# A change to a kernel

A Trainium2 kernel in raw Bass for eight cores. Each change is traced through the code before it is run; then its result is given, and at the end why.

## The inputs

From the reference program:

~~~python
D_MODEL = 1024
BATCH = 8
SEQ = 8192
DEPTH = 1
DEC_BATCH = 2
DEC_SEQ = 8192
PAST_LEN = 128
GRID_W = 64
N_HEADS = 8
HEAD_DIM = 64
D_ATTN = N_HEADS * HEAD_DIM
D_CONV = 512
CONV_W = 3
WIN_ROWS_MAX = 8
WIN_COLS = 16
COL_BLOCK = 16
KEY_COL_BLOCK = COL_BLOCK + WIN_COLS
N_COL_BLOCKS = GRID_W // COL_BLOCK
N_BRANCHES = 2
D_IN_PROJ = 3 * D_ATTN + 3 * D_CONV + N_BRANCHES * D_MODEL
D_FF = ((8 * D_MODEL + 3 * 256 - 1) // (3 * 256)) * 256
RMS_EPS = 1e-6
NEG_INF = -1e30
kernel_name = "hybrid_natten_shortconv_encoder"
def setup_inputs(seed: int = 0) -> dict:
    key = jax.random.key(seed)
    ks = jax.random.split(key, 16)
    f32 = jnp.float32
    n = lambda k, shape, s: jax.random.normal(k, shape, f32) * s
    return {
        "x_prompt": n(ks[0], (BATCH, SEQ, D_MODEL), 1.0),
        "x_sample": n(ks[1], (DEC_BATCH, DEC_SEQ, D_MODEL), 1.0),
        "norm_mix_g": 1.0 + n(ks[2], (DEPTH, D_MODEL), 0.02),
        "w_in": n(ks[3], (DEPTH, D_MODEL, D_IN_PROJ), D_MODEL ** -0.5),
        "b_gate": n(ks[4], (DEPTH, N_BRANCHES * D_MODEL), 0.02),
        "rpb": n(ks[5], (DEPTH, N_HEADS, 2 * WIN_ROWS_MAX - 1, 2 * WIN_COLS - 1), 0.5),
        "conv_w": n(ks[6], (DEPTH, CONV_W, D_CONV), CONV_W ** -0.5),
        "w_attn_branch": n(ks[7], (DEPTH, D_ATTN, D_MODEL), D_ATTN ** -0.5),
        "w_conv_branch": n(ks[8], (DEPTH, D_CONV, D_MODEL), D_CONV ** -0.5),
        "w_out": n(ks[9], (DEPTH, D_MODEL, D_MODEL), D_MODEL ** -0.5),
        "norm_ffn_g": 1.0 + n(ks[10], (DEPTH, D_MODEL), 0.02),
        "w_ffn_in": n(ks[11], (DEPTH, D_MODEL, 2 * D_FF), D_MODEL ** -0.5),
        "w_ffn_down": n(ks[12], (DEPTH, D_FF, D_MODEL), D_FF ** -0.5),
        "norm_final_g": 1.0 + n(ks[13], (D_MODEL,), 0.02),
    }
~~~

## The kernel

This version passes the check below. Parts that the changes do not touch are left out, as marked.

~~~python
import math
import numpy as np
from contextlib import ExitStack
import concourse.bass as bass
import concourse.mybir as mybir
from concourse.bass_utils import run_bass_kernel_spmd
F32 = mybir.dt.float32
BF16 = mybir.dt.bfloat16
AF = mybir.ActivationFunctionType
ALU = mybir.AluOpType
D = 1024
DA = 512
DC = 512
DFF = 2816
NH = 8
GW = 64
NCORES = 8
EPS = 1e-6
NEG = -30000.0
NSLOT = 5
class Res:
    __slots__ = ("name", "w", "r")
    def __init__(self, name):
        self.name = name
        self.w = None
        self.r = {}
class Op:
    __slots__ = ("eng", "fn", "deps", "key", "val", "need", "dma")
class Sched:
    ENGS = ("sp", "pe", "act", "dve", "pool")
    def __init__(self):
        self.q = {e: [] for e in self.ENGS}
        self.dma_cnt = {}
    def op(self, eng, fn, R=(), W=(), dma=None):
        o = Op()
        o.eng, o.fn, o.dma = eng, fn, dma
        o.need = dma is not None
        o.key = dma if dma is not None else eng
        o.val = 0
        if dma is not None:
            self.dma_cnt[dma] = self.dma_cnt.get(dma, 0) + 1
            o.val = 16 * self.dma_cnt[dma]
        deps = {}
        def add(d, raw):
            if d is None or d is o:
                return
            if d.dma is None and o.dma is None and d.eng == eng:
                if eng == "pe" or not raw:
                    return
            deps[id(d)] = d
        for r in R:
            add(r.w, True)
        for r in W:
            add(r.w, False)
            for x in r.r.values():
                add(x, False)
        o.deps = list(deps.values())
        for d in o.deps:
            d.need = True
        for r in R:
            r.r[eng if dma is None else ("d", id(o))] = o
        for r in W:
            r.w = o
            r.r = {}
        self.q[eng].append(o)
        return o
    def barrier_op(self, eng, deps):
        o = Op()
        o.eng, o.fn, o.dma, o.need, o.key, o.val = eng, None, None, False, eng, 0
        o.deps = list(deps)
        for d in o.deps:
            d.need = True
        self.q[eng].append(o)
        return o
    def finalize(self):
        for e in self.ENGS:
            c = 0
            for o in self.q[e]:
                if o.dma is None and o.need and o.fn is not None:
                    c += 1
                    o.val = c
    def emit(self, eng, handle, sems):
        waited = {}
        for o in self.q[eng]:
            for d in o.deps:
                if waited.get(d.key, 0) < d.val:
                    handle.wait_ge(sems[d.key], d.val)
                    waited[d.key] = d.val
            if o.fn is None:
                continue
            ins = o.fn(handle)
            if o.need:
                ins.then_inc(sems[o.key], 16 if o.dma is not None else 1)
def chunk_masks(NB, RS, total_rows):
    RC = NB * 8
    out = {}
    for b in range(1, NB + 1):
        for i in range(4):
            for o in range(-3, 4):
                some = np.zeros((2, 2), bool)
                every = np.ones((2, 2), bool)
                for core in range(NCORES):
                    r0 = core * RC + 8 * (b - 1) + 2 * i
                    for qr in range(2):
                        r = (r0 + qr) % RS
                        seq = (r0 + qr) // RS
                        rs = min(max(r - 4, 0), RS - 8)
                        for kr in range(2):
                            kx = r0 + 2 * o + kr
                            ok = 0 <= kx < total_rows and kx // RS == seq and rs <= kx % RS < rs + 8
                            some[qr, kr] |= ok
                            every[qr, kr] &= ok
                out[b, i, o] = (some, every)
    return out
def bias_columns(masks):
    out = {}
    for (b, i, o), (some, every) in masks.items():
        if some.any() and not every.all():
            for qr in range(2):
                if some[qr].any() or some[0].any():
                    out[b, i, o, qr] = len(out)
    return out
def slots_of(i):
    ol = [-2, -1, 0, 1, 2]
    if i == 0:
        ol = ol + [3]
    if i == 3:
        ol = [-3] + ol
    return sorted(ol)
def build_program(NB, RS, total_rows):
    nc = bass.Bass("TRN2", target_bir_lowering=False)
    NBT = NB + 2
    S = Sched()
    masks = chunk_masks(NB, RS, total_rows)
    bcol = bias_columns(masks)
    def din(name, shape, dt=F32):
        return nc.dram_tensor(name, list(shape), dt, kind="ExternalInput").ap()
# ... lines 138 to 154 left out
    y_d = nc.dram_tensor("y", [NB * 512, D], F32, kind="ExternalOutput").ap()
    s_win = nc.dram_tensor("s_win", [10, 128, 8, 512], BF16).ap()
    s_wbr = nc.dram_tensor("s_wbr", [2, 128, 8, 512], BF16).ap()
    s_wout = nc.dram_tensor("s_wout", [2, 128, 8, 512], BF16).ap()
    s_wfi = nc.dram_tensor("s_wfi", [11, 128, 8, 2, 256], BF16).ap()
    s_wfd = nc.dram_tensor("s_wfd", [2, 128, 22, 512], BF16).ap()
    s_x1 = nc.dram_tensor("s_x1", [4, 128, D], F32).ap()
    es = ExitStack()
    with es:
        def sb(name, shape, dt):
            return es.enter_context(nc.sbuf_tensor("sb_" + name, list(shape), dt))
# ... lines 166 to 196 left out
        NXN = 4
        xntm = [sb(f"xntm{i}", [128, D], BF16) for i in range(NXN)]
        xntmR = [Res(f"xntm{i}") for i in range(NXN)]
        xw = sb("xw", [128, 4, D], F32)
        xwR = [Res(f"xw{i}") for i in range(4)]
        qT = sb("qT", [128, 4, 2, 512], BF16)
        qTR = Res("qT")
        NTMP = 4
# ... lines 205 to 224 left out
        NST = 8
# ... lines 226 to 229 left out
        ps = es.enter_context(nc.psum_tensor("ps", [128, 4096], F32))
        bankR = [Res(f"bank{i}") for i in range(8)]
        def bank(k):
            return ps[:, k * 512:(k + 1) * 512]
        def bank_bf(k):
            return ps[:, k * 512:(k + 1) * 512].bitcast(BF16)
        SB0, PV0 = 4, 6
        cnt = {"mm": 0, "tp": 0, "st": 0, "tmp": 0, "xn": 0, "pe": 0, "at": 0}
        def turn(what, n):
            k = cnt[what] % n
            cnt[what] += 1
            return k
        def next_mm():
            return turn("mm", 4)
        def cload(dst, src, key, res):
            S.op("sp", lambda e, d=dst, s=src: e.dma_start(out=d, in_=s), W=[res], dma=key)
        def const_loads():
            for n, (dst, src) in enumerate(((rbias, rb_d), (bg16, bg16_d), (cw, cw_d), (cm, cm_d), (cvt, cv_d))):
                cload(dst[:, :], src, f"c{n}", partR[n])
            cload(gffn[:, :], gffn_d, "c5", gainR["ffn"])
            cload(gfin[:, :], gfin_d, "c6", gainR["fin"])
        partR = [Res(f"part{n}") for n in range(5)]
        def memsets():
            S.op("dve", lambda e: e.memset(negh[:, :], -0.5), W=[neghR])
            S.op("dve", lambda e: e.memset(pH[:, :], 0.0), W=[pHR])
            for i in range(3):
                S.op("dve", lambda e, i=i: e.memset(vv[i][:, :, :, 64:65], 1.0), W=vR[i])
            S.op("dve", lambda e: e.memset(qT[:, :, :, :], 0.0), W=[qTR])
        def const_work():
            cm3 = cm[:, :].rearrange("p (b t) -> p b t", t=2)
            for c in range(4):
                S.op("dve", lambda e, c=c: e.tensor_scalar(out=w0m[:, c, :], in0=cm3[:, :, 0], scalar1=cw[:, c * 3:c * 3 + 1],
                                                            scalar2=None, op0=ALU.mult), R=partR, W=[constR])
                S.op("dve", lambda e, c=c: e.tensor_scalar(out=w2m[:, c, :], in0=cm3[:, :, 1], scalar1=cw[:, c * 3 + 2:c * 3 + 3],
                                                            scalar2=None, op0=ALU.mult), R=partR, W=[constR])
            S.op("dve", lambda e: e.tensor_scalar(out=bg16[:, :], in0=bg16[:, :], scalar1=0.5, scalar2=None, op0=ALU.mult),
                 R=partR, W=[constR])
        wgR = {}
        def cast(gk, dst, src):
            if gk not in wgR:
                wgR[gk] = Res("wg")
            S.op("pool", lambda e: e.dma_start(out=dst, in_=src), W=[wgR[gk]], dma="wg_" + "_".join(str(x) for x in gk))
        def kp(ap):
            return ap.rearrange("(k p) w -> p k w", p=128)
        def cast_group(gk):
# ... lines 275 to 277 left out
            elif gk[0] == "win":
                g = gk[1]
                dst = s_win[g].rearrange("p k (u w) -> p k u w", u=2)
                for u in range(2):
                    c0 = 3072 + u * 1024 + (g - 6) * 256
                    cast(gk, dst[:, :, u, :], kp(w_in_d[:, c0:c0 + 256]))
            elif gk[0] == "wbr":
                for u, wd in ((0, w_ab_d), (1, w_cb_d)):
# ... lines 286 to 288 left out
            elif gk[0] == "wfi":
                for u in range(2):
                    c0 = u * DFF + gk[1] * 256
                    cast(gk, s_wfi[gk[1]][:, :, u, :], kp(w_fi_d[:, c0:c0 + 256]))
            else:
                k0, k1 = KC0[gk[1]][gk[3]], KC0[gk[1]][gk[3] + 1]
                cast(gk, s_wfd[gk[2]][:, k0:k1, :], kp(w_fd_d[k0 * 128:k1 * 128, gk[2] * 512:(gk[2] + 1) * 512]))
        er5 = er[:, :, :].rearrange("p o (h r q) -> p o h r q", h=NH, r=2)
        def er_stage(h):
            if h < 2:
                return mx[:, 4 * h:4 * h + 4, :], [r for c in range(4 * h, 4 * h + 4) for r in mxR[c]]
            if h < 5:
                return zT[h - 2][:, :, :], [zTR[h - 2]]
            return ((aT[:, :, :], aTR), (cT[:, :, :], cTR), (hT[:, 8:12, :], hTR[8:12]))[h - 5]
        def er_head(h):
            buf, res = er_stage(h)
            eg = buf.rearrange("p a b -> p (a b)").bitcast(F32)[:, 0:960].rearrange("p (d q) -> p d q", d=15)
            def load():
                S.op("sp", lambda e: e.dma_start(out=eg, in_=rpbx_d[:, h, :, :]), W=res, dma=f"egh{h}")
            def work():
                S.op("act", lambda e: e.activation(out=eg, in_=eg, func=AF.Exp), R=res, W=res)
                for qr in range(2):
                    for kr in range(2):
                        d0 = 1 + kr - qr
                        p0, p1 = kr * 64, kr * 64 + 64
                        S.op("dve", lambda e, qr=qr, p0=p0, p1=p1, d0=d0: e.tensor_tensor(
                            out=er5[p0:p1, :, h, qr, :], in0=eg[p0:p1, d0:d0 + 13:2, :],
                            in1=cvt[p0:p1, :].unsqueeze(1).to_broadcast([64, 7, 64]), op=ALU.mult),
                            R=res + [partR[4]], W=[erR])
# ... lines 318 to 320 left out
        KVW = [("win", 1), ("win", 2), ("win", 3), ("win", 5)]
        def w_ffn():
            out = []
            for ph in range(2):
                out += [("wfi", ph * NG0 + gi) for gi in range((NG0, NG1)[ph])]
                out += [("wfd", ph, n, s) for n in range(2) for s in range(2)]
            return out
        def w_mixer(b):
            out = [("win", 4), ("wbr", 0), ("win", 6), ("win", 7), ("wbr", 1), ("win", 8), ("win", 9)]
            if 1 < b < NB:
                out += [("win", 0)]
            out += [("wout", 0), ("wout", 1)]
            if 1 < b < NB:
                out += KVW
            return out
        wseq = [("win", 1), ("win", 2), ("win", 0), ("win", 3), ("win", 5)] + [("win", 0)] + KVW + w_mixer(1)
        for b in range(2, NB + 1):
            wseq = wseq + w_mixer(b) + w_ffn()
        wseq = wseq + w_ffn()
        first_use = list(dict.fromkeys(wseq))
        def group_src(gk):
            if gk[0] == "win":
                return s_win[gk[1]].rearrange("p k w -> p (k w)")
            if gk[0] == "wbr":
                return s_wbr[gk[1]].rearrange("p k w -> p (k w)")
            if gk[0] == "wout":
                return s_wout[gk[1]].rearrange("p k w -> p (k w)")
            if gk[0] == "wfi":
                return s_wfi[gk[1]].rearrange("p k u w -> p (k u w)")
            k0, k1 = KC0[gk[1]][gk[3]], KC0[gk[1]][gk[3] + 1]
            return s_wfd[gk[2]][:, k0:k1, :].rearrange("p k w -> p (k w)")
        wstate = {"use": 0, "load": 0, "cast": 0, "cap": 1}
        def cast_upto(n):
            while wstate["cast"] < min(n, len(first_use)):
                cast_group(first_use[wstate["cast"]])
                wstate["cast"] += 1
        def casts_at(u):
            early = (4, 5, 6, 8, 8, 11, 11, 12, 12, 13)
            return early[u] if u < len(early) else 14 + (u - len(early)) * 3 // 4
        def wfill(upto):
            while wstate["load"] < min(upto, len(wseq), wstate["cap"]):
                li = wstate["load"]
                sl = li % NSLOT
                src = group_src(wseq[li])
                cast_upto(first_use.index(wseq[li]) + 1)
                S.op("sp", lambda e, sl=sl, src=src: e.dma_start(out=ring[sl][:, 0:src.shape[1]], in_=src),
                     R=[wgR[wseq[li]]], W=[ringR[sl]], dma=f"ring{sl}")
                wstate["load"] += 1
        def wnext(expect, keep=0):
            cast_upto(casts_at(wstate["use"]))
            u = wstate["use"]
            assert wseq[u] == expect, (wseq[u], expect)
            wfill(u - keep + NSLOT)
            wstate["use"] += 1
            return ring[u % NSLOT], ringR[u % NSLOT]
        waiting = []
        def later(n, fn):
            waiting.append([n, fn])
        def tick():
            due = [w for w in waiting if w[0] <= 1]
            waiting[:] = [[w[0] - 1, w[1]] for w in waiting if w[0] > 1]
            for _, fn in due:
                fn()
        def mm_group(out_ap, bankres, pairs, start=True, stop=True):
            n = len(pairs)
            for k, (l, r, rs) in enumerate(pairs):
                S.op("pe", lambda e, l=l, r=r, k=k: e.matmul(out_ap, l, r, start=(start and k == 0), stop=(stop and k == n - 1),
                                                             skip_group_check=not (start and stop)),
                     R=rs, W=[bankres])
        casting = {"on": True}
        def side_engine():
            return "dve" if casting["on"] else "pool"
        def rstd_of(src_ap, srcR, junk_ap, junkR):
            k = turn("st", NST)
            S.op("act", lambda e: e.activation(out=junk_ap, in_=src_ap, func=AF.Square, accum_out=st[:, k, 0:1]),
                 R=[srcR], W=[junkR, stR[k]])
            S.op("pool", lambda e: e.tensor_scalar(out=st[:, k, 1:2], in0=st[:, k, 0:1], scalar1=1.0 / D, scalar2=EPS,
                                                   op0=ALU.mult, op1=ALU.add), R=[stR[k]], W=[stR[k]])
            S.op("pool", lambda e: e.tensor_tensor(out=st[:, k, 2:3], in0=st[:, k, 1:2], in1=negh[:, 0:1], op=ALU.pow),
                 R=[stR[k], neghR], W=[stR[k]])
            return k
        def norm_tile(src_ap, srcR, gain, gR, lag=2):
            xi = turn("xn", NXN)
            k = rstd_of(src_ap, srcR, xntm[xi][:, :], xntmR[xi])
            def scale():
                S.op("dve", lambda e: e.scalar_tensor_tensor(out=xntm[xi][:, :], in0=src_ap, scalar=st[:, k, 2:3],
                                                             in1=gain[:, :], op0=ALU.mult, op1=ALU.mult),
                     R=[srcR, stR[k], gR], W=[xntmR[xi]])
            if lag:
                later(lag, scale)
            else:
                scale()
            return xi
        def transpose_to(src_tm, srcR, nchunk, dst_ap, dstRs):
            tb = SB0 + turn("tp", 2)
            pb = bank_bf(tb)
            for c in range(nchunk):
                S.op("pe", lambda e, c=c: e.transpose(pb[:, c * 128:(c + 1) * 128], src_tm[:, c * 128:(c + 1) * 128],
                                                      ident[:, :]), R=[srcR, identR], W=[bankR[tb]])
            src3 = pb[:, 0:nchunk * 128].rearrange("p (c t) -> p c t", c=nchunk)
            S.op("dve", lambda e: e.tensor_copy(out=dst_ap, in_=src3), R=[bankR[tb]], W=dstRs)
        xn_of = {}
        def xb(b):
            return (hT, xnT0R) if b == 0 or (b == 3 and guest["on"]) else (xnT[b % 2], xnTR[b % 2])
        def move_in():
            S.op("sp", lambda e: e.dma_start(out=xnT[1][:, :, :], in_=hT[:, 0:8, :]), R=xnT0R, W=xnTR[1], dma="mv")
            guest["on"] = False
        guest = {"on": True}
        def at_of(b):
            return (hT[:, 8:12, :], aT2R) if b == 2 else (aT, aTR)
        aT2R = [Res(f"aT2_{i}") for i in range(4)]
        def pre_load(b, i):
            tok0 = (b * 4 + i) * 128
            q, key = ("sp", "xinh") if casting["on"] else ("pool", "xin")
            S.op(q, lambda e: e.dma_start(out=xin[:, :], in_=x_d[tok0:tok0 + 128, :]), W=[xinR], dma=key)
        def pre_norm(b, i, lag=2):
            xn_of[b, i] = norm_tile(xin[:, :], xinR, gmix, gainR["mix"], lag)
        def pre_tr(b, i):
            xi = xn_of[b, i]
            transpose_to(xntm[xi], xntmR[xi], 8, xb(b)[0][:, 0:8, i * 128:(i + 1) * 128], [xb(b)[1][i]])
        def proj(w3, wr, c, b, t0=0, t1=512):
            bk = next_mm()
            xt, xr = xb(b)
            xr = xr[t0 // 128:(t1 + 127) // 128]
            mm_group(bank(bk)[:, 0:t1 - t0], bankR[bk],
                     [(w3[:, kc, c * 128:(c + 1) * 128], xt[:, kc, t0:t1], [wr] + xr) for kc in range(8)])
            return bk
        def w8(t):
            return t[:, :].rearrange("p (k w) -> p k w", k=8)
        def span_of(b):
            if b == 0:
                return (256, 512), (448, 512)
            if b == NBT - 1:
                return (0, 256), (0, 64)
            return (0, 512), (0, 512)
        def kv_units(blocks):
            ws = {}
            units = []
            def k_unit(b, hc, first):
                ks = b % 3
                t0, t1 = span_of(b)[0]
                if first:
                    ws["k"] = wnext(("win", 1))
                wt, wr = ws["k"]
                bk = proj(w8(wt), wr, hc, b, t0, t1)
                S.op("act", lambda e: e.activation(out=kT[ks][:, hc, t0:t1], in_=bank(bk)[:, 0:t1 - t0], func=AF.Copy),
                     R=[bankR[bk]], W=[kTR[ks]])
            def v_unit(b, i, first):
                ks = b % 3
                xt, xr = xb(b)
                if first:
                    ws["v"] = wnext(("win", 2))
                wt, wr = ws["v"]
                w3 = w8(wt)
                bk = next_mm()
                mm_group(bank(bk), bankR[bk], [(xt[:, kc, i * 128:(i + 1) * 128], w3[:, kc, :], [wr, xr[i]])
                                               for kc in range(8)])
                S.op("dve", lambda e: e.tensor_copy(out=vv[ks][:, i, :, 0:64], in_=bank(bk).rearrange("p (h d) -> p h d", h=NH)),
                     R=[bankR[bk]], W=[vR[ks][i]])
            for b in blocks:
                t0, t1 = span_of(b)[0]
                for hc in range(4):
                    units.append((8 * (t1 - t0) / 512, lambda b=b, hc=hc: k_unit(b, hc, b == blocks[0] and hc == 0)))
            for b in blocks:
                t0, t1 = span_of(b)[0]
                for i in range(t0 // 128, t1 // 128):
                    units.append((8, lambda b=b, i=i, f=(b == blocks[0] and i == t0 // 128): v_unit(b, i, f)))
            return units
        def z_units(blocks):
            ws = {}
            units = []
            def u_unit(b, c, first):
                z0, z1 = span_of(b)[1]
                if first:
                    ws["u"] = wnext(("win", 3))
                    ws["c"] = wnext(("win", 5), keep=1)
                us = turn("tmp", NTMP)
                ws["us"] = us
                bk = proj(w8(ws["u"][0]), ws["u"][1], c, b, z0, z1)
                S.op("act", lambda e: e.activation(out=tmp[us][:, 0:z1 - z0], in_=bank(bk)[:, 0:z1 - z0], func=AF.Copy),
                     R=[bankR[bk]], W=[tmpR[us]])
            def c_unit(b, c):
                ks = b % 3
                z0, z1 = span_of(b)[1]
                us = ws["us"]
                bk = proj(w8(ws["c"][0]), ws["c"][1], c, b, z0, z1)
                S.op("dve", lambda e: e.tensor_tensor(out=zT[ks][:, c, z0:z1], in0=bank(bk)[:, 0:z1 - z0],
                                                      in1=tmp[us][:, 0:z1 - z0], op=ALU.mult),
                     R=[bankR[bk], tmpR[us]], W=[zTR[ks]])
            for c in range(4):
                for b in blocks:
                    w = 8 * (span_of(b)[1][1] - span_of(b)[1][0]) / 512
                    units.append((w, lambda b=b, c=c: u_unit(b, c, b == blocks[0] and c == 0)))
                    units.append((w, lambda b=b, c=c: c_unit(b, c)))
            return units
        def q_units(b):
            ws = {}
            def unit(hc):
                if hc == 0:
                    ws["q"] = wnext(("win", 0))
                bk = proj(w8(ws["q"][0]), ws["q"][1], hc, b)
                for hh in range(2):
                    S.op("act", lambda e, hh=hh: e.activation(
                        out=qT[hh * 64:hh * 64 + 64, hc, hh, :], in_=bank(bk)[hh * 64:hh * 64 + 64, :], func=AF.Copy, scale=0.125),
                        R=[bankR[bk]], W=[qTR])
            return [(8, lambda hc=hc: unit(hc)) for hc in range(4)]
        def conv_parts(b, c):
            ks = b % 3
            zp, zn = (b - 1) % 3, (b + 1) % 3
            def one():
                S.op("dve", lambda e: e.tensor_scalar(out=cvo[:, :], in0=zT[ks][:, c, :],
                                                      scalar1=cw[:, c * 3 + 1:c * 3 + 2], scalar2=None, op0=ALU.mult),
                     R=[zTR[ks], constR, cvoR], W=[cvoR])
                S.op("dve", lambda e: e.scalar_tensor_tensor(out=cvo[:, 1:512], in0=zT[ks][:, c, 0:511],
                                                             scalar=cw[:, c * 3:c * 3 + 1], in1=cvo[:, 1:512],
                                                             op0=ALU.mult, op1=ALU.add),
                     R=[zTR[ks], constR, cvoR], W=[cvoR])
            def two():
                S.op("dve", lambda e: e.scalar_tensor_tensor(out=cvo[:, 0:1], in0=zT[zp][:, c, 511:512],
                                                             scalar=w0m[:, c, b:b + 1], in1=cvo[:, 0:1],
                                                             op0=ALU.mult, op1=ALU.add),
                     R=[zTR[zp], constR, cvoR], W=[cvoR])
                S.op("dve", lambda e: e.scalar_tensor_tensor(out=cvo[:, 511:512], in0=zT[zn][:, c, 0:1],
                                                             scalar=w2m[:, c, b:b + 1], in1=cvo[:, 511:512],
                                                             op0=ALU.mult, op1=ALU.add),
                     R=[zTR[zn], constR, cvoR], W=[cvoR])
            def three():
                S.op("dve", lambda e: e.scalar_tensor_tensor(out=cT[:, c, 0:511], in0=zT[ks][:, c, 1:512],
                                                             scalar=cw[:, c * 3 + 2:c * 3 + 3], in1=cvo[:, 0:511],
                                                             op0=ALU.mult, op1=ALU.add),
                     R=[zTR[ks], constR, cvoR], W=[cTR[c]])
                S.op("dve", lambda e: e.tensor_copy(out=cT[:, c, 511:512], in_=cvo[:, 511:512]), R=[cvoR], W=[cTR[c], cvoR])
            return [one, two, three]
        def bg_units(b):
            ws = {}
            def unit(c):
                if c == 0:
                    ws["g"] = wnext(("win", 4))
                bk = proj(w8(ws["g"][0]), ws["g"][1], c, b)
                S.op("dve", lambda e: e.tensor_tensor(out=cT[:, c, :], in0=bank(bk), in1=cT[:, c, :], op=ALU.mult),
                     R=[bankR[bk], cTR[c]], W=[cTR[c]])
            return [(8, lambda c=c: unit(c)) for c in range(4)]
        def attn_chunks(b, tiles=range(4)):
            sides = []
            for i in tiles:
# ... lines 566 to 570 left out
                for m, (s_, o, some, every) in enumerate(olist):
                    sides.append(attn_side(b, i, s_, o, some, every, m == 0, m == len(olist) - 1))
                    if m == 0 and i > 0:
                        sides.append(attn_tr(b, i - 1))
            return sides + ([(lambda: None, None), attn_tr(b, 3)] if 3 in tiles else [])
        def attn_side(b, i, s_, o, some, every, first, last):
            g2 = 4 * b + i + o
# ... lines 578 to 580 left out
            def pre():
                rows = [0, 1] if some[0].any() else [1]
                q0 = i * 128 + (0 if 0 in rows else 64)
                nq = 64 * len(rows)
                for hc in range(4):
                    bk = SB0 + hc // 2
                    oap = bank(bk).rearrange("p (a g q) -> p a g q", a=2, g=2)[:, hc % 2, :, 128 - nq:128]
                    S.op("pe", lambda e, hc=hc, oap=oap: e.matmul(
                        oap, kT[k2][:, hc, i2 * 128:(i2 + 1) * 128], qT[:, hc, :, q0:q0 + nq], start=(hc % 2 == 0), stop=True,
                        skip_group_check=True),
                        R=[kTR[k2], qTR], W=[bankR[bk]])
                sbk = [bankR[SB0], bankR[SB0 + 1]]
                ps8 = ps[:, SB0 * 512:SB0 * 512 + 1024]
                pb = turn("pe", 2)
                ph = 64 if half else 128
                if len(rows) == 2 and every.all():
                    S.op("act", lambda e: e.activation(out=pexp[pb][:, :], in_=ps8, func=AF.Exp), R=sbk, W=[pexpR[pb]])
                else:
                    pe4 = pexp[pb][:, :].rearrange("p (h r q) -> p h r q", h=NH, r=2)
                    ps4 = ps8.rearrange("p (h r q) -> p h r q", h=NH, r=2)
                    for qr in rows:
                        col = bcol[b, i, o, qr]
                        S.op("act", lambda e, qr=qr, col=col: e.activation(
                            out=pe4[0:ph, :, qr, :], in_=ps4[0:ph, :, qr, :], func=AF.Exp, bias=rbias[0:ph, col:col + 1]),
                            R=sbk + [constR], W=[pexpR[pb]])
                if half:
                    v4 = [t.rearrange("p (h r q) -> p h r q", h=NH, r=2)[0:64, :, 1, :]
                          for t in (pH[:, :], pexp[pb][:, :], er[:, o + 3, :])]
                    S.op("dve", lambda e: e.tensor_tensor(out=v4[0], in0=v4[1], in1=v4[2], op=ALU.mult),
                         R=[pexpR[pb], erR], W=[pHR])
                    held["p"] = (pH, pHR)
                else:
                    S.op("dve", lambda e: e.tensor_tensor(out=pT[pb][:, :], in0=pexp[pb][:, :], in1=er[:, o + 3, :], op=ALU.mult),
                         R=[pexpR[pb], erR], W=[pTR[pb]])
                    held["p"] = (pT[pb], pTR[pb])
            def post():
                p, pR = held["p"]
                for h in range(NH):
                    bk = PV0 + h // 4
                    oap = bank(bk)[:, (h % 4) * 65:(h % 4) * 65 + 65]
                    S.op("pe", lambda e, oap=oap, h=h: e.matmul(
                        oap, p[:, h * 128:(h + 1) * 128], vv[k2][:, i2, h, :], start=(first and h % 4 == 0), stop=last,
                        skip_group_check=True),
                        R=[pR, vR[k2][i2]], W=[bankR[bk]])
                if last:
# ... lines 626 to 629 left out
                    S.op("dve", lambda e: e.reciprocal(out=rden[ri][:, :].rearrange("p (b h) -> p b h", b=2), in_=pv4[:, :, :, 64]),
                         R=pvR, W=[rdenR[ri]])
                    for hb in range(2):
                        S.op("dve", lambda e, hb=hb: e.tensor_tensor(
                            out=atm[ri][:, hb * 256:(hb + 1) * 256].rearrange("p (h d) -> p h d", h=4),
                            in0=pv4[:, hb, :, 0:64],
                            in1=rden[ri][:, hb * 4:(hb + 1) * 4].unsqueeze(2).to_broadcast([128, 4, 64]), op=ALU.mult),
                            R=pvR + [rdenR[ri]], W=[atmR[ri]])
            return pre, post
        def attn_tr(b, i):
            def pre():
                at, atR = at_of(b)
                transpose_to(atm[i % 2], atmR[i % 2], 4, at[:, :, i * 128:(i + 1) * 128], [atR[i]])
            return pre, None
        def merge_units(b):
            xs = b % 2
            ws = {}
            units = []
            def g_unit(c, u):
                kq, j = c // 2, c % 2
                if u == 0 and c % 4 == 0:
                    ws["br"] = wnext(("wbr", c // 4))
                if u == 0 and j == 0:
                    ws["g"] = wnext(("win", 6 + kq), keep=1 + kq % 2)
                wt, wr = ws["g"]
                wg = wt[:, :].rearrange("p (k u j w) -> p k j u w", k=8, j=2, u=2)
                gs = turn("tmp", NTMP)
                ws["t", u] = gs
                bk = next_mm()
                mm_group(bank(bk), bankR[bk], [(wg[:, kc, j, u, :], xnT[xs][:, kc, :], [wr] + xnTR[xs]) for kc in range(8)])
                S.op("act", lambda e: e.activation(out=tmp[gs][:, :], in_=bank(bk), func=AF.Tanh, scale=0.5,
                                                   bias=bg16[:, 8 * u + c:8 * u + c + 1]),
                     R=[bankR[bk], constR], W=[tmpR[gs]])
            def b_unit(c, u):
                wt, wr = ws["br"]
                w3 = w8(wt)
                cc = c % 4
                gs = ws["t", u]
                bk = next_mm()
                if u == 0:
                    at, atR = at_of(b)
                    prs = [(w3[:, kc, cc * 128:(cc + 1) * 128], at[:, kc, :], [wr] + atR) for kc in range(4)]
                else:
                    prs = [(w3[:, 4 + kc, cc * 128:(cc + 1) * 128], cT[:, kc, :], [wr, cTR[kc]]) for kc in range(4)]
                mm_group(bank(bk), bankR[bk], prs)
                S.op("dve", lambda e: e.scalar_tensor_tensor(out=tmp[gs][:, :], in0=tmp[gs][:, :], scalar=1.0, in1=bank(bk),
                                                             op0=ALU.add, op1=ALU.mult),
                     R=[bankR[bk], tmpR[gs]], W=[tmpR[gs]])
                if u == 1:
                    ga, gc = ws["t", 0], ws["t", 1]
                    S.op(side_engine(), lambda e: e.tensor_tensor(out=mx[:, c, :], in0=tmp[ga][:, :], in1=tmp[gc][:, :], op=ALU.add),
                         R=[tmpR[ga], tmpR[gc]], W=mxR[c])
            for c in range(8):
                for u in range(2):
                    units.append((8, lambda c=c, u=u: g_unit(c, u)))
                for u in range(2):
                    units.append((4, lambda c=c, u=u: b_unit(c, u)))
            return units
        def load_xw(b, i):
            tok0 = (b * 4 + i) * 128
            q, key = ("sp", f"xwh{i}") if b < 3 else ("pool", f"xw{i}")
            later(0 if b < 3 else 5, lambda: S.op(q, lambda e: e.dma_start(out=xw[:, i, :], in_=x_d[tok0:tok0 + 128, :]),
                                                  W=[xwR[i]], dma=key))
        x1R = [Res(f"x1_{i}") for i in range(4)]
        def spill(i):
            S.op("sp", lambda e: e.dma_start(out=s_x1[i], in_=xw[:, i, :]), R=[xwR[i]], W=[x1R[i]], dma=f"x1s{i}")
        def main_rows():
            return [(xw[:, i, :], xwR[i], f"xw{i}") for i in range(4)]
        def main_mx():
            return mx, mxR
        last_mx = xnT[(NB + 1) % 2]
        last_mxR = [xnTR[(NB + 1) % 2] for c in range(8)]
        last_rows = [(t[:, :, :].rearrange("p a b -> p (a b)").bitcast(F32), r, f"x1{n}")
                     for n, (t, r) in enumerate(list(zip(kT, kTR)) + [(zT[0], zTR[0])])]
        def unspill():
            for i in range(4):
                ap, res, key = last_rows[i]
                S.op("pool", lambda e, i=i, ap=ap: e.dma_start(out=ap, in_=s_x1[i]), R=[x1R[i]], W=[res], dma=key)
        def norm_spilled(i):
            ap, res, _ = last_rows[i]
            xn_of["f", 1, i] = norm_tile(ap, res, gffn, gainR["ffn"])
        def wout_units(b):
            ws = {}
            units = []
            def unit(i, n):
                if i == 0 and n == 0:
                    a = wnext(("wout", 0))
                    ws["o"] = (a, wnext(("wout", 1), keep=1))
                wt, wr = ws["o"][n]
                w3 = w8(wt)
                bk = next_mm()
                mm_group(bank(bk), bankR[bk], [(mx[:, kc, i * 128:(i + 1) * 128], w3[:, kc, :], [wr, mxR[kc][i]])
                                               for kc in range(8)])
                S.op("dve", lambda e: e.scalar_tensor_tensor(out=xw[:, i, n * 512:(n + 1) * 512], in0=bank(bk), scalar=0.5,
                                                             in1=xw[:, i, n * 512:(n + 1) * 512], op0=ALU.mult, op1=ALU.add),
                     R=[bankR[bk], xwR[i]], W=[xwR[i]])
                if n == 1 and b > 1:
                    xn_of["f", b, i] = norm_tile(xw[:, i, :], xwR[i], gffn, gainR["ffn"], 5 if b == 2 else 2)
            for i in range(4):
                for n in range(2):
                    units.append((8, lambda i=i, n=n: unit(i, n)))
            return units
        def norm2_tr(b, i):
            def pre():
                xi = xn_of["f", b, i]
                fx, fxR = (last_mx, last_mxR) if b == 1 else main_mx()
                transpose_to(xntm[xi], xntmR[xi], 8, fx[:, :, i * 128:(i + 1) * 128], [fxR[c][i] for c in range(8)])
            return pre, None
        final_stores = []
        def ffn_units(b, mxs=main_mx(), rows=main_rows()):
            fx, fxR = mxs
            ws = {}
            units = []
            def in_unit(ph, gi, jj, u):
                if jj == 0 and u == 0:
                    ws["fi"] = wnext(("wfi", ph * NG0 + gi))
                wt, wr = ws["fi"]
                w5 = wt[:, :].rearrange("p (k u j w) -> p k j u w", k=8, j=2, u=2)
                jl = gi * 2 + jj
                bk = next_mm()
                mm_group(bank(bk), bankR[bk], [(w5[:, kc, jj, u, :], fx[:, kc, :], [wr] + fxR[kc]) for kc in range(8)])
                if u == 0:
                    ss = turn("tmp", NTMP)
                    ws["s"] = ss
                    S.op("act", lambda e: e.activation(out=tmp[ss][:, :], in_=bank(bk), func=AF.Tanh, scale=0.5),
                         R=[bankR[bk]], W=[tmpR[ss]])
                    S.op("dve", lambda e: e.scalar_tensor_tensor(out=tmp[ss][:, :], in0=tmp[ss][:, :], scalar=1.0, in1=bank(bk),
                                                                 op0=ALU.add, op1=ALU.mult),
                         R=[bankR[bk], tmpR[ss]], W=[tmpR[ss]])
                else:
                    ss = ws["s"]
                    S.op("dve", lambda e: e.tensor_tensor(out=hT[:, jl, :], in0=bank(bk), in1=tmp[ss][:, :], op=ALU.mult),
                         R=[bankR[bk], tmpR[ss]], W=[hTR[jl]])
            def dn_unit(ph, n, s, i):
                if i == 0:
                    ws["fd"] = wnext(("wfd", ph, n, s))
                    if s == 0:
                        ws["bk"] = [next_mm() for _ in range(4)]
                k0, k1 = KC0[ph][s], KC0[ph][s + 1]
                wt, wr = ws["fd"]
                w3 = wt[:, 0:(k1 - k0) * 512].rearrange("p (k w) -> p k w", w=512)
                bk = ws["bk"][i]
                base = KC0[ph][0]
                mm_group(bank(bk), bankR[bk], [(hT[:, kc - base, i * 128:(i + 1) * 128], w3[:, kc - k0, :], [wr, hTR[kc - base]])
                                               for kc in range(k0, k1)], start=(s == 0), stop=(s == 1))
                if s == 0:
                    return
                row, rowR, key = rows[i]
                S.op("dve", lambda e: e.scalar_tensor_tensor(out=row[:, n * 512:(n + 1) * 512], in0=bank(bk), scalar=0.5,
                                                             in1=row[:, n * 512:(n + 1) * 512], op0=ALU.mult, op1=ALU.add),
                     R=[bankR[bk], rowR], W=[rowR])
                if ph == 1 and n == 1:
                    xi = turn("tmp", NTMP)
                    k = rstd_of(row, rowR, tmp[xi][:, :].bitcast(BF16), tmpR[xi])
                    def scale():
                        S.op("dve", lambda e: e.scalar_tensor_tensor(out=row, in0=row, scalar=st[:, k, 2:3],
                                                                     in1=gfin[:, :], op0=ALU.mult, op1=ALU.mult),
                             R=[rowR, stR[k], gainR["fin"]], W=[rowR])
                        tok0 = ((b - 1) * 4 + i) * 128
                        final_stores.append(S.op("pool", lambda e: e.dma_start(out=y_d[tok0:tok0 + 128, :], in_=row),
                                                 R=[rowR], dma=key))
                        if 1 < b < NB:
                            load_xw(b + 1, i)
                    later(2, scale)
            for ph in range(2):
                for gi in range((NG0, NG1)[ph]):
                    for jj in range(2):
                        for u in range(2):
                            units.append((8, lambda ph=ph, gi=gi, jj=jj, u=u: in_unit(ph, gi, jj, u)))
                for n in range(2):
                    for s in range(2):
                        for i in range(4):
                            units.append((KC0[ph][s + 1] - KC0[ph][s], lambda ph=ph, n=n, s=s, i=i: dn_unit(ph, n, s, i)))
            return units
        def weave(units, sides, lead=0.0, until=1.0, extras=()):
            total = float(sum(w for w, _ in units))
            span = (until - lead) * total
            at = [lead * total + span * k / max(1, len(sides)) for k in range(len(sides))]
            extras = sorted(extras, key=lambda x: x[0])
            done, ns, nx, post = 0.0, 0, 0, None
            for w, f in units + [(0, None)]:
                last = f is None
                while nx < len(extras) and (last or extras[nx][0] * total <= done):
                    extras[nx][1]()
                    nx += 1
                while ns < len(sides) and (last or at[ns] <= done + 1e-9):
                    if post is not None:
                        post()
                    pre, post = sides[ns]
                    pre()
                    ns += 1
                if not last:
                    f()
                    tick()
                    done += w
            if post is not None:
                post()
        def conv_extras(b):
            parts = [p for c in range(4) for p in conv_parts(b, c)]
            return [(0.05 + 0.9 * k / len(parts), p) for k, p in enumerate(parts)]
        def conv_behind_z(b):
            return [(0.25 * (c + 1) + 0.07 * k + 0.01, p) for c in range(4) for k, p in enumerate(conv_parts(b, c))]
        def pre_tiles(b):
            return () if b >= NBT else (0, 1) if b == NBT - 1 else (0, 1, 2, 3)
        def pre_extras(b):
            out = []
            for i in pre_tiles(b):
                out.append((0.02 + 0.22 * i, lambda i=i: pre_load(b, i)))
                out.append((0.14 + 0.22 * i, lambda i=i: pre_norm(b, i, 5 if casting["on"] else 2)))
            return out
        def pre_slow(b, i0):
            return [(0.02 + 0.5 * k + 0.24 * n, lambda k=k, f=f: f(b, i0 + k))
                    for k in range(2) for n, f in enumerate((pre_load, lambda b, i: pre_norm(b, i, 6)))]
# ... lines 843 to 847 left out
        def early_load(n):
            ap, res, key = stage[n % len(stage)]
            tok0 = (early[n][0] * 4 + early[n][1]) * 128
            S.op("sp", lambda e: e.dma_start(out=ap, in_=x_d[tok0:tok0 + 128, :]), W=[res], dma=key)
        def early_square(n):
            ap, res, _ = stage[n % len(stage)]
            xi = turn("xn", NXN)
            xn_of[early[n]] = xi
            scales[n] = (xi, rstd_of(ap, res, xntm[xi][:, :], xntmR[xi]), ap, res)
        def early_scale(n):
            xi, k, ap, res = scales[n]
            S.op("dve", lambda e: e.scalar_tensor_tensor(out=xntm[xi][:, :], in0=ap, scalar=st[:, k, 2:3], in1=gmix[:, :],
                                                         op0=ALU.mult, op1=ALU.mult),
                 R=[res, stR[k], gainR["mix"]], W=[xntmR[xi]])
# ... lines 862 to 891 left out
        def trs(b):
            return [((lambda i=i: pre_tr(b, i)), None) for i in pre_tiles(b)]
# ... lines 894 to 901 left out
        for b in range(2, NB + 1):
            nt = b + 2
            if b < NB:
                weave(bg_units(b) + merge_units(b), [], extras=pre_slow(4, 2) if b == 2 else ())
                weave(q_units(b + 1) + wout_units(b), trs(nt))
                weave(kv_units((nt,)) + z_units((nt,)), [norm2_tr(b, i) for i in range(4)], lead=0.35 if b == 2 else 0.25)
                weave(ffn_units(b), attn_chunks(b + 1), extras=conv_extras(b + 1) + pre_extras(nt + 1))
                casting["on"] = False
            else:
                unspill()
                weave(bg_units(b) + merge_units(b), [], extras=[(0.4 + 0.15 * i, lambda i=i: norm_spilled(i)) for i in range(4)])
# ... lines 913 to 917 left out
        assert wstate["use"] == len(wseq)
        S.barrier_op("sp", final_stores[-8:])
        S.finalize()
        keys = set()
# ... lines 922 to 924 left out
        sems = {k: es.enter_context(nc.semaphore(f"s_{k}")) for k in sorted(keys)}
        block = es.enter_context(nc.Block())
        @block.sync
        def _(eng):
            S.emit("sp", eng, sems)
        @block.tensor
        def _(eng):
            S.emit("pe", eng, sems)
        @block.scalar
        def _(eng):
            S.emit("act", eng, sems)
        @block.vector
        def _(eng):
            S.emit("dve", eng, sems)
        @block.gpsimd
        def _(eng):
            S.emit("pool", eng, sems)
    return nc
def host_consts(core, NB, RS, total_rows):
    RC = NB * 8
# ... lines 945 to 963 left out
def run_layer(xall, RS, w, NB):
    import ml_dtypes
    total_rows = xall.shape[0] // GW
    RC = NB * 8
# ... lines 968 to 1011 left out
def kernel(x_prompt, x_sample, norm_mix_g, w_in, b_gate, rpb, conv_w, w_attn_branch, w_conv_branch, w_out,
# ... lines 1013 to 1016 left out
    RS = seq // GW
    xall = np.concatenate([xp.reshape(-1, D), xs.reshape(-1, D)], axis=0)
    total_rows = xall.shape[0] // GW
    NB = total_rows // NCORES // 8
# ... lines 1021 to 1027 left out
~~~

## The check

Each version is built for the chip and then run in the instruction-level simulator with its race detector on. The run must end, and the outputs must be finite and agree with the reference within bounds. A version can fail by a data race, a semaphore race, a deadlock, NaN or inf, wrong values, a read of memory that it has not written, or a refusal by the build. The simulator fills memory that was never written with NaN and refuses most reads of bytes that still belong to an earlier tile. The race detector takes semaphore waits and drains, with what follows from them, as order. Queue order serves between TensorE's matmuls and transposes, except in the row-tile case below; on another engine it does not order a compute instruction's write after an earlier compute instruction's read, whatever the distance. It also counts as data races, when nothing orders them, two engines on one PSUM bank and 32-partition quadrant, reads included; two matmuls from different row tiles of one tiling mode into one bank and quadrant; and two Pool instructions in which different Q7 cores both read or both write the same 16 partitions, the cores being counted from each operand's start partition. A wait on an engine's compute instruction covers its earlier compute instructions. Most reads of SBUF or PSUM bytes last written under another tensor's name are refused, padding included.

## Change 1, to the kernel above

~~~diff
--- before.py
+++ after.py
@@ -1,4 +1,3 @@
-import math
 import numpy as np
 from contextlib import ExitStack
 import concourse.bass as bass
@@ -6,6 +5,7 @@
 from concourse.bass_utils import run_bass_kernel_spmd
 F32 = mybir.dt.float32
 BF16 = mybir.dt.bfloat16
+I32 = mybir.dt.int32
 AF = mybir.ActivationFunctionType
 ALU = mybir.AluOpType
 D = 1024
@@ -18,6 +18,7 @@
 EPS = 1e-6
 NEG = -30000.0
 NSLOT = 5
+ND = 3
 class Res:
     __slots__ = ("name", "w", "r")
     def __init__(self, name):
@@ -419,6 +420,8 @@
                                                       ident[:, :]), R=[srcR, identR], W=[bankR[tb]])
             src3 = pb[:, 0:nchunk * 128].rearrange("p (c t) -> p c t", c=nchunk)
             S.op("dve", lambda e: e.tensor_copy(out=dst_ap, in_=src3), R=[bankR[tb]], W=dstRs)
+        def dma_transpose_to(xi, dst_ap, dstRs):
+            S.op("sp", lambda e: e.dma_start_transpose(out=dst_ap, in_=xntm[xi][:, :]), R=[xntmR[xi]], W=dstRs, dma=f"xt{xi}")
         xn_of = {}
         def xb(b):
             return (hT, xnT0R) if b == 0 or (b == 3 and guest["on"]) else (xnT[b % 2], xnTR[b % 2])
@@ -437,7 +440,11 @@
             xn_of[b, i] = norm_tile(xin[:, :], xinR, gmix, gainR["mix"], lag)
         def pre_tr(b, i):
             xi = xn_of[b, i]
-            transpose_to(xntm[xi], xntmR[xi], 8, xb(b)[0][:, 0:8, i * 128:(i + 1) * 128], [xb(b)[1][i]])
+            dst, dstRs = xb(b)[0][:, 0:8, i * 128:(i + 1) * 128], [xb(b)[1][i]]
+            if b < 4:
+                transpose_to(xntm[xi], xntmR[xi], 8, dst, dstRs)
+            else:
+                dma_transpose_to(xi, dst, dstRs)
         def proj(w3, wr, c, b, t0=0, t1=512):
             bk = next_mm()
             xt, xr = xb(b)
@@ -733,7 +740,7 @@
             def pre():
                 xi = xn_of["f", b, i]
                 fx, fxR = (last_mx, last_mxR) if b == 1 else main_mx()
-                transpose_to(xntm[xi], xntmR[xi], 8, fx[:, :, i * 128:(i + 1) * 128], [fxR[c][i] for c in range(8)])
+                dma_transpose_to(xi, fx[:, :, i * 128:(i + 1) * 128], [fxR[c][i] for c in range(8)])
             return pre, None
         final_stores = []
         def ffn_units(b, mxs=main_mx(), rows=main_rows()):
~~~

### Trace

1. The diff, hunk by hunk.
 - `import math` goes.
 - `I32` and `ND = 3` are added as names.
 - `dma_transpose_to` is added. It puts a DMA transpose on `sp` with key `xt{xi}`. It reads `xntm[xi]` ([128, 1024] BF16) and writes a [128, 8, 128] slice.
 - `pre_tr` keeps the PE path for `b < 4` and uses the DMA path from block 4 into `xnT[b % 2]`.
 - `norm2_tr` uses the DMA path for all blocks, into `mx` or `last_mx`. PSUM banks 4 and 5 lose those transposes.

2. Names. Does any printed line use `math.`? None does: `chunk_masks`, `bias_columns` and the builder use `np` and plain arithmetic. `host_consts`, `run_layer` and `kernel` are partly left out, so a use there cannot be seen. `I32` and `ND` have no printed reader, and no buffer is sized by them.

3. Operand legality. The source `xntm[xi][:, :]` is BF16 with 128 partitions and 1024 columns. The destination slice of `xnT`, `mx` or `last_mx` is 128 x 8 x 128 with 2-byte elements, since `transpose_to` copied BF16 PSUM data there for BF16 matmuls. The Trainium skill's DMA page asks that a plain transpose be issued from SP or ACT, write SBUF, hold 2-byte elements, have a partition dim that is a multiple of 16, and be 32-byte aligned. The tile offset is i*256 bytes and the chunk pitch is 1024 bytes, both multiples of 32. No accumulate or cast is asked for. The base addresses of these tensors come from the allocator.

4. Shape and layout. The old path did, for c = 0..7, a transpose of columns c*128..c*128+127, so dst[p, c, t] = src[t, c*128+p]. A plain transpose of [128, 1024] has 1024 rows of 128. Folded onto 128 partitions with chunk as the middle dim, row c*128+p lands at [p, c, :], which is the same map. The destination's dim 0 alone carries partitions, and the later dims step inside the row. Whether the builder folds a 3-D output in this way is not printed. Element counts agree: 131072 on each side. This remains the main uncertainty.

5. Source data. Who writes `xntm[xi]` before the transpose? `norm_tile` records the ACT square (junk into `xntm[xi]`), then `scale` on DVE through `later`. In `Sched.op`, `R=[xntmR[xi]]` gives the last writer. With `o.dma` set, the shortcut `d.dma is None and o.dma is None` cannot drop it, so SP waits on `dve`.

6. Is `scale` recorded before the transpose? Take b = 2: `wout_units(2)` calls `norm_tile` for i = 3 in its last unit with lag 5. That same unit's `tick` leaves 4. The next weave has `lead=0.35`, over kv (32 + 32) and z (64) = 128 weight for a whole block. The first side is therefore at 44.8, after 6 units of weight 8 (48), hence 6 ticks. The scale for i = 3 is recorded at the fourth tick, before even side 0. For b = 3 the lag is 2 and lead 0.25 gives 32, which is 4 units. For b = NB and the final b = 1 call, the weaves lie in left-out lines, but the position of the call does not change with this diff.

7. Source reuse. Slots rotate by `turn("xn", 4)`. The next ACT square has `W=[junkR]` with junkR = `xntmR[xi]`. The DMA entered `r.r[("d", id(o))]`, so `add(x, False)` makes ACT wait for `xt{xi}` at its full value, for example 16 for the first use. The next DVE scale waits for ACT through the write after write on `xntmR`. No overwrite can precede the DMA's read.

8. Semaphore values. `dma_cnt` gives 16, 32, 48 and so on per `xt{xi}`. Could two DMAs on one key be in flight, so that partial counts mix? Transpose n+1 on slot xi waits for a DVE scale, which waited for the ACT square, which waited for `xt{xi} >= 16n`. That holds also when an intervening PE transpose of block 3 or less uses the slot, because the first ACT square after the DMA already takes the wait. So only one DMA per key is ever open. The `waited` table in `emit` skips only values already reached.

9. Destination reads. `norm2_tr` writes `fxR[c][i]` for c = 0..7. The matmuls in `in_unit` have `R=[wr] + fxR[kc]`, four tiles, so PE waits on the DMAs of all four tiles. For block 4, `proj` reads `xr` of the spanned tiles, and `merge_units` reads `xnTR[xs]`. All of them name the written resources.

10. Destination overwrite. Block 4 goes into `xnT[0]` during `weave(q_units(3) + wout_units(2), trs(4))`. The last readers of `xnT[0]` as block 2 are `bg_units(2)` and `merge_units(2)`, both recorded before. Those PE reads stand in `r.r["pe"]` as the latest, and SP waits for it; a wait on an engine's compute instruction covers its earlier compute instructions. For `mx`, `wout_units(2)` reads `mxR[kc][i]` and the next weave overwrites it: same mechanism. Later, `merge_units` writes `mx` from DVE or Pool with `W=mxR[c]`. That comes after the FFN matmuls, which themselves waited for the transposes.

11. Last block. `pre_tiles(NBT - 1)` gives tiles 0 and 1 only. With NB = 20, NBT is 22, so block 21 goes into `xnT[1]` in the b = 19 trip. `last_mx` is `xnT[21 % 2] = xnT[1]`, with resources `xnTR[1]` for every c. The eight entries of `[fxR[c][i] ...]` are then one Res repeated. In the write loop `r.w = o; r.r = {}` repeats harmlessly, and `add` returns for `d is o`.

12. Deadlock. SP now waits for DVE ahead of ring loads. Every dependency points to an op recorded earlier, each queue follows recording order, and `finalize` counts in the same order. The earliest unfinished op can always proceed, so no cycle arises. `cast_upto` still precedes each ring load.

13. Transpose streams. The skill warns that two transposing streams in flight corrupt both outputs, and that remote writes next to a transpose can hang. All printed transposes are on SP, one stream, and Pool's DMAs are plain or casting ones. Ordinary DMAs beside a transpose need nothing. Each core works alone in the printed code.

14. PSUM after removal. The `tp` turns shift by an even number before each `attn_tr`, so `attn_tr` keeps the same one of banks 4 and 5. `bankR[tb]` is in W of the transposes and R of the copy, and the score matmuls write the same Res with `start=(hc % 2 == 0)`. Parity therefore matters to neither data nor ordering. The copy's removed wait on PE is replaced by the SP waits of steps 5 and 10.

15. Semaphores and descriptors. Four keys are added to 33 weight-cast keys and some dozens of others, under the 256 on the core, of which some are reserved. Do they reach `sems`? The collecting lines 922 to 924 are left out. The `xt` ops carry `o.key` exactly as other DMA ops do. One transpose handles 128 rows of 2 KiB, far from 65,535 descriptors per engine on any tile-wise scheme.

16. Weighing. No race, cycle or stale read follows from the printed lines. The riskiest new access is the SP write to `mx` and `xnT`, ordered by `for x in r.r.values(): add(x, False)` before and `r.w = o` after. What remains is whether the builder takes an SBUF source with a 3-D output in the chunk order of step 4. A refusal would come first, wrong values second. The forecast is a pass.

Verdict before the run: it passes the check (chance of passing: 75 in 100).

### Result

The version passed the check. It also gave the right result on a Trainium2 chip.

## Why change 1 passed

A near version failed with a semaphore race:

~~~text
SemaphoreRace: Activation (I-32291) waits for semaphore $176 s_xt >= 32, which can be met by SP (I-240) (incremented it to 32) and also by SP (I-246) (incremented it to 64): on hardware the wait may pass after either.
~~~

From that version to this one:

~~~diff
--- before.py
+++ after.py
@@ -421,6 +421,6 @@
             src3 = pb[:, 0:nchunk * 128].rearrange("p (c t) -> p c t", c=nchunk)
             S.op("dve", lambda e: e.tensor_copy(out=dst_ap, in_=src3), R=[bankR[tb]], W=dstRs)
-        def dma_transpose_to(src_tm, srcR, dst_ap, dstRs):
-            S.op("sp", lambda e: e.dma_start_transpose(out=dst_ap, in_=src_tm[:, :]), R=[srcR], W=dstRs, dma="xt")
+        def dma_transpose_to(xi, dst_ap, dstRs):
+            S.op("sp", lambda e: e.dma_start_transpose(out=dst_ap, in_=xntm[xi][:, :]), R=[xntmR[xi]], W=dstRs, dma=f"xt{xi}")
         xn_of = {}
         def xb(b):
@@ -445,5 +445,5 @@
                 transpose_to(xntm[xi], xntmR[xi], 8, dst, dstRs)
             else:
-                dma_transpose_to(xntm[xi], xntmR[xi], dst, dstRs)
+                dma_transpose_to(xi, dst, dstRs)
         def proj(w3, wr, c, b, t0=0, t1=512):
             bk = next_mm()
@@ -741,5 +741,5 @@
                 xi = xn_of["f", b, i]
                 fx, fxR = (last_mx, last_mxR) if b == 1 else main_mx()
-                dma_transpose_to(xntm[xi], xntmR[xi], fx[:, :, i * 128:(i + 1) * 128], [fxR[c][i] for c in range(8)])
+                dma_transpose_to(xi, fx[:, :, i * 128:(i + 1) * 128], [fxR[c][i] for c in range(8)])
             return pre, None
         final_stores = []
~~~

The likeliest place to break was completion counting. `norm2_tr` issues a block's four transposes from four different slots, and nothing makes one wait for another. `dma=f"xt{xi}"` gives each slot its own semaphore.

On one slot the order is closed. The transpose enters `xntmR[xi]` as a reader. The next ACT square lists that resource in `W`, so it waits for the full count. The DVE scale waits for the square, and the next transpose waits for the scale. Hence a slot never has two transposes open.

The near version used `dma="xt"`, so all slots counted 16, 32, 48, 64 on `s_xt`. Its message shows Activation waiting for 32, met by I-240 reaching 32 and also by I-246 reaching 64. The wait is likely the square that reuses the second transpose's slot, while later transposes from other slots were ordered neither after it nor after the increments it counted.

The rule comes from the message. The Trainium skill's DMA page agrees: with two DMAs in flight on one semaphore, early engine completions of the second can fill the first's count, so each in-flight slot needs its own. The near version was not run on a chip, as far as shown.

The trace in hindsight. Step 8 decided it: one open DMA per key, through square, scale and transpose, backed by step 7.

Step 11 has one false clause: "`add` returns for `d is o`". The dependency loop ends before `r.w = o` is set, so `o` is never met there; the repeated Res is merged by `deps[id(d)]`. Its finding stands.

Recounted and right: 44.8 and 6 ticks in step 6, NB 20 in step 11, 33 cast keys in step 15.

The result settles step 4's doubt on the 3-D output order, step 3's base alignment, and step 2's unseen uses of `math`. Steps 2, 6 and 15 left something to omitted lines; step 6 also skipped the short weave at b = 19, where the lag of 2 still fits.

To carry over. When PE transposes become DMA transposes issued from rotating buffers, check that each later DMA on a completion semaphore is ordered after every wait for an earlier count, or after the increments which that wait counted. One semaphore per buffer slot, with the slot's next writer waiting for the full count before the slot's next DMA, is one way to get this.
